# Hybrid block: gated linear attention, state-space scan and feed-forward network

A Trainium2 kernel in Tile, and a series of changes to it. Each change is traced through the code, then its result is given.

The kernel projects 512 sequence tokens and 16 meta tokens through `w_in`, with each operand split into a high and a low `F32R` part, and feeds four attention heads, eight state-space blocks and the gates. Most dense projections run as entries of `dense`, one per `slot()`, and the main loop interleaves them with the blocks' `turns`, `kernels`, `scan` and `output` and with the heads' steps. TensorE writes PSUM tiles from `bank()`, VectorE and ScalarE evacuate them, and DMAs pass intermediates through DRAM tiles such as `ud`, `kpad` and `bd`. Slot releases are tracked per tile. A tile that shares a tag takes a slot at its first write; where no slot is free, it waits until an earlier tile's accesses are done.

## The inputs

The reference program's inputs, by name, type and shape:

~~~text
x: float32 [1, 512, 1024]
meta_tokens: float32 [16, 1024]
g_mix_pre: float32 [1, 1024]
w_in: float32 [1, 1024, 6160]
w_gate_up: float32 [1, 16, 512]
b_gate: float32 [1, 512]
gla_norm_g: float32 [1, 4, 256]
w_o_gla: float32 [1, 1024, 1024]
a_re: float32 [1, 64, 64]
a_im: float32 [1, 64, 64]
log_step: float32 [1, 64]
b_re: float32 [1, 64, 64, 16]
b_im: float32 [1, 64, 64, 16]
c_re: float32 [1, 64, 16, 64]
c_im: float32 [1, 64, 16, 64]
d_skip: float32 [1, 1024]
w_glu: float32 [1, 1024, 2048]
b_glu: float32 [1, 2048]
w_out: float32 [1, 1024, 1024]
g_mix_post: float32 [1, 1024]
g_ffn_pre: float32 [1, 1024]
w_ff1: float32 [1, 1024, 4096]
w_ff2: float32 [1, 4096, 1024]
g_ffn_post: float32 [1, 1024]
~~~

## The kernel

This version passes the check below. Parts that the changes do not touch are left out, as marked.

~~~python
from contextlib import ExitStack
from itertools import zip_longest
import concourse.bass as bass
import concourse.tile as tile
from concourse import mybir
from concourse._compat import with_exitstack
from concourse.masks import make_identity
F32 = mybir.dt.float32
F32R = mybir.dt.float32r
I32 = mybir.dt.int32
AF = mybir.ActivationFunctionType
ALU = mybir.AluOpType
PSUM = bass.MemoryType.PSUM
DRAM = bass.MemoryType.DRAM
P = 128
D = 1024
KT = D // P
SEQ = 512
NM = 16
NT = NM + SEQ
HALVES = ((0, 256), (256, NT))
TT = SEQ // P
HEADS = 4
DK = 128
DV = 256
DFF = 4096
MF = DFF // P
EPS = 1e-6
LINE = 64
LEAD = 32
TAIL = 56
TAU = 16.0
CH = 64
T8 = 8
NCK = NT // T8
NST = NCK - 1
GRP = 64
NST_N = 64
HG = 16
GB = 8
NBLK = GRP // GB
C_Q, C_K, C_V, C_R, C_A, C_U, C_ZG, C_ZS = 0, 512, 1024, 2048, 3072, 3088, 4112, 5136
@with_exitstack
def hybrid_block(ctx: ExitStack, tc: tile.TileContext, io, out: bass.AP):
    nc = tc.nc
    V, S, G = nc.vector, nc.scalar, nc.gpsimd
# ... lines 47 to 49 left out
        def matmul(*args, **kw):
            ins = nc.tensor.matmul(*args, **kw)
            return tc.keep_in_program_order(ins) if pinned[0] else ins
        @staticmethod
        def transpose(*args, **kw):
            ins = nc.tensor.transpose(*args, **kw)
            return tc.keep_in_program_order(ins) if pinned[0] else ins
# ... lines 57 to 59 left out
        def __init__(self, engine):
            self.engine = engine
        def __getattr__(self, name):
            return lambda *args, **kw: tc.keep_in_program_order(getattr(self.engine, name)(*args, **kw))
    def mk(pool, shape, dt=F32, tag=None, **kw):
        count[0] += 1
        name = f"{tag or 'x'}_{count[0]}"
        size = 1
        for n in shape[1:]:
            size *= n
        if pool not in lined or size % LINE == 0:
            return pool.tile(shape, dt, tag=tag or name, name=name, **kw)
        t = pool.tile([shape[0], -(-size // LINE) * LINE], dt, tag=tag or name, name=name, **kw)[:, :size]
        if len(shape) == 2:
            return t
        dims = " ".join("abcd"[: len(shape) - 1])
        return t.rearrange(f"p ({dims}) -> p {dims}", **dict(zip("abcd", shape[1:])))
    def f32(t):
        return t.bitcast(F32)
    def pool(name, bufs=1, space=None, stack=None, side="left", padded=False):
# ... lines 80 to 82 left out
        made = (stack or ctx).enter_context(tc.tile_pool(name=name, bufs=bufs, **kw))
# ... lines 84 to 91 left out
    cst.tile([P, LEAD], F32, tag="lead", name="lead")
    pool("top", side="right").tile([P, TAIL], F32, tag="tail", name="tail")
# ... lines 94 to 104 left out
    V_GN, V_BGLU, V_BGATE, V_D = 0, 8, 24, 28
    f8 = vecs[:, 36:44]
    s0, inv0, k0 = (vecs[:, c : c + TT] for c in (44, 48, 52))
    def bank(tag="sm"):
        return mk(ps_mm if tag == "mm" else ps_sm, [P, 512], tag=tag)
# ... lines 110 to 132 left out
    def split_hi(dst, src, scale=1.0):
        return S.activation(dst, src, AF.Copy, scale=scale)
# ... lines 135 to 146 left out
    def split_w(raw):
        hi = split_w_hi(raw)
        return hi, split_w_lo(raw, hi)
    def load_w(src):
        return [split_w(raw_w(src[:, c : c + P])[1]) for c in range(0, src.shape[1], P)]
    def mm3(ps, whi, wlo, xhi, xlo, kt, within=None):
# ... lines 153 to 158 left out
        return last
    def feat_tile(w, xh, xl, c0, c1, ps, m=P, kt=KT, within=None):
        hi, lo = w
        return mm3(ps, lambda k: hi[:, k, :m], lambda k: lo[:, k, :m], lambda k: xh[:, k, c0:c1], lambda k: xl[:, k, c0:c1], kt, within)
    def turned_tokens(src, n, q, tag):
# ... lines 164 to 166 left out
        return pv[:, :, :n]
    def transpose_tokens(src, n, hi, lo, col, tag="mm"):
        for q in range(2):
            pv = turned_tokens(src, n, q, tag)
            dst = slice(4 * q, 4 * q + 4)
            split_hi(hi[:, dst, col : col + n], pv)
            V.tensor_sub(lo[:, dst, col : col + n], pv, f32(hi)[:, dst, col : col + n])
    def cmul(pl, orr, oi, ar, ai, br, bi, shape, tag, eng=V, bufs=1):
        ta = mk(pl, shape, tag=tag + "a", bufs=bufs)
        tb = mk(pl, shape, tag=tag + "b", bufs=bufs)
# ... lines 177 to 201 left out
    px = pool("px", stack=s1, padded=True)
    pinned[0] = True
    xh, xl = (mk(px, [P, KT, LINE + SEQ], F32R, tag=t)[:, :, :NT] for t in ("xh", "xl"))
    w_in = io["w_in"][0]
    sg = ExitStack()
    pg = pool("pg", stack=sg)
    ud = mk(dr, [NBLK, GB, HG, T8, NCK], tag="ud")
    scale_rows = []
    def u_took(ps, ut, q, raw=False):
        a = HALVES[q][0]
        src = ps.rearrange("p (c s) -> p s c", s=T8)
        first, n = NM // T8, 32
        parts = [(first + a // T8, 0, n)]
        if q:
            parts.append((0, n, first))
        for to, c, n in parts:
            dst, got = ut[:, :, to : to + n], src[:, :, c : c + n]
            if raw:
                V.tensor_mul(dst, got, scale_rows[0][:, :, to : to + n])
            else:
                S.copy(dst, got)
    def u_half(w, ut, q):
        a, b = HALVES[q]
        ps = bank("mm")
        feat_tile(w, xh, xl, a, b, ps[:, : b - a])
        u_took(ps, ut, q)
    def u_out(blk, ut):
        nc.gpsimd.dma_start(ud[blk].rearrange("g h s c -> (g h) s c"), ut)
    def u_tile(shape=[P, T8, NCK]):
        return mk(pg, shape, tag="ut", bufs=3)
    Lr = mk(p5, [P, 9, GRP], tag="Lr")
    Li = mk(p5, [P, 9, GRP], tag="Li")
    CA = mk(p5, [P, GRP, HG], tag="CA")
    CB = mk(p5, [P, GRP, HG], tag="CB")
    BA = mk(p5, [P, GRP, HG], tag="BA")
# ... lines 237 to 241 left out
    N = 64
    ab = mk(qc, [P, 3, N], tag="ab")
    tri = mk(pg, [P, TT, P], I32, tag="tri")
    def scratch():
        return mk(pg, [P, TT, P], tag="sc0", bufs=1)
# ... lines 247 to 252 left out
    MAGIC = 12582912.0
    class Noted:
        def __init__(self):
            self.ops = []
        def __getattr__(self, name):
            return lambda *args, **kw: self.ops.append(lambda: getattr(V, name)(*args, **kw))
    def sc2(o, i, a, b, op0, op1):
        N_.tensor_scalar(o, i, a, b, op0=op0, op1=op1)
    def fma(o, i, a, c):
        N_.scalar_tensor_tensor(o, i, a, c, op0=ALU.mult, op1=ALU.add)
# ... lines 263 to 278 left out
    def noted(go):
        nonlocal N_
        N_ = Noted()
        go()
        return N_.ops
    def in_turn(*lists):
        return [op for ops in zip_longest(*lists) for op in ops if op]
    N_ = None
# ... lines 287 to 352 left out
    def products():
        N_.tensor_mul(mag, are, dt)
        N_.tensor_mul(th, aim, dt)
# ... lines 356 to 374 left out
    def behind():
        return tc.issue_after(loaded.ins) if loaded else ExitStack()
    def first_w(queue, i, k, n):
        return queue.dma_start(raws[i][:, k : k + n], w_in[k * P : (k + n) * P, C_U + i * P : C_U + (i + 1) * P].rearrange("(k p) n -> p k n", p=P))
# ... lines 379 to 388 left out
    idle = bank()
    def busy(n, cols=256):
        for _ in range(n):
            PE.matmul(idle[:, :cols], ones[:, :P], ones[:, :cols], start=True, stop=True)
# ... lines 393 to 424 left out
    V, S = InOrder(nc.vector), InOrder(nc.scalar)
# ... lines 426 to 432 left out
    def squared(i):
        xt, n = xts[i]
        S.activation(xt[:n], xt[:n], AF.Square, accum_out=ss[:n, i : i + 1])
# ... lines 436 to 446 left out
    def spread(q):
        ps = bank()
        for j, i in enumerate(range(3 * q, 3 * q + 2) if not q else range(2, TT + 1)):
            n = xts[i][1]
            PE.matmul(ps[:, j * P : j * P + n], rs[:n, i : i + 1].to_broadcast([n, P]), ident[:n, :n], start=True, stop=True)
        return ps
    def rows_of(q, ps):
        a, b = HALVES[q]
        S.copy(rows[:, a:b], ps[:, : b - a])
        src = ps.rearrange("p (c s) -> p s c", s=T8)
        S.copy(rowp[:, :, 2 + a // T8 : 34 + a // T8], src[:, :, :32])
        if q:
            S.copy(rowp[:, :, :2], src[:, :, 32:34])
    def scaled(q, ks):
        cols = slice(*HALVES[q])
        for k in ks:
            V.scalar_tensor_tensor(xT[:, k, cols], xT[:, k, cols], g8[:, k : k + 1], rows[:, cols], op0=ALU.mult, op1=ALU.mult)
    def high(q, ks):
        cols = slice(*HALVES[q])
        for k in ks:
            S.copy(xh[:, k, cols], xT[:, k, cols])
    def low(q, ks):
        cols = slice(*HALVES[q])
        for k in ks:
            kk = slice(k, k + 2)
            V.tensor_sub(xl[:, kk, cols], xT[:, kk, cols], f32(xh)[:, kk, cols])
    def raw_product(w, q, ps, within=None):
        a, b = HALVES[q]
        feat_tile(w, rh, rl, a, b, ps[:, : b - a], within=within)
    def side_by_side(ws, q, pss):
        a, b = HALVES[q]
        for k in range(KT):
            for (hi, lo), ps in zip(ws, pss):
                for i, (w, t) in enumerate(((hi, rh), (hi, rl), (lo, rh))):
                    PE.matmul(ps[:, : b - a], w[:, k], t[:, k, a:b], start=(k == 0 and i == 0), stop=(k == KT - 1 and i == 2))
    def split_part(w, raw, kk):
        split_hi(w[0][:, kk], raw[:, kk])
        V.tensor_sub(w[1][:, kk], raw[:, kk], f32(w[0])[:, kk])
    uts = [u_tile() for _ in range(3)] + [mk(qc, [P, T8, NCK], tag=f"ut{i}") for i in (3, 4)]
    busy(5)
    w0, w1 = (tuple(mk(wp, [P, KT, P], F32R, tag=t, bufs=3) for t in ("whi", "wlo")) for _ in range(2))
    for k in range(KT):
        taken_raw(k, 0)
        for w, raw in zip((w0, w1), raws):
            if k in (0, 2):
                split_part(w, raw, slice(k, k + 2))
            elif k == 4:
                split_part(w, raw, slice(k, KT))
# ... lines 495 to 517 left out
    scaled(0, range(4, 6))
    rooted(slice(2, TT + 1))
    scaled(0, range(6, 8))
    high(0, range(0, 4))
# ... lines 522 to 533 left out
    raw_product(w4, 0, last[4])
    for k in range(0, KT, 2):
        scaled(1, (k, k + 1))
        high(1, (k, k + 1))
        if k:
            low(1, (k - 2,))
    low(1, (KT - 2,))
    last[5] = bank()
    raw_product(w4, 1, last[5])
    wa = mk(pg, [P, KT, 32], F32R, tag="wa")
    S.activation(wa[:, :, :16], wraw, AF.Copy)
    V.tensor_sub(wa[:, :, 16:], wraw, f32(wa)[:, :, :16])
    def late_take(i, q):
        ps = pair2[:, 256 * (i - 2) : 256 * (i - 1)] if q == 0 and i < 4 else {(0, 1): last[0], (1, 1): last[1], (2, 1): last[2], (3, 1): last[3], (4, 0): last[4], (4, 1): last[5]}[i, q]
        u_took(ps, uts[i], q, True)
        if q:
            u_out(i, uts[i])
# ... lines 551 to 567 left out
    STACK = ((0, 32), (32, 64), (64, 96))
    wgr = mk(pga, [96, 512], F32R, tag="wgr")
    alow = mk(pga, [96, NT], F32R, tag="alow")
    def gate_weights():
        split_hi(wgr, wgu)
        V.tensor_sub(wgr[64:], wgu[64:], f32(wgr)[64:])
    def low_rank():
        for a, b in HALVES:
# ... lines 576 to 582 left out
            V.tensor_sub(alow[l0:l1, a:b], ps[:32], f32(alow)[h0:h1, a:b])
    ga = mk(pga, [P, HEADS, NT], tag="ga")
    mn = mk(pga, [P, HEADS, NT], tag="mn")
    bd = mk(dr, [HEADS, P, NT], tag="bd")
    nbg = mk(pga, [P, HEADS], tag="nbg")
    S.activation(nbg, vecs[:, V_BGATE : V_BGATE + HEADS], AF.Copy, scale=-1.0)
    def gate_up(h):
        for a, b in HALVES:
            ps = bank()[:, : b - a]
            PE.matmul(ps, wgr[:, h * P : (h + 1) * P], alow[:, a:b], start=True, stop=True)
            bg = vecs[:, V_BGATE + h : V_BGATE + h + 1]
            S.activation(ga[:, h, a:b], ps, AF.Abs, bias=bg)
            S.activation(mn[:, h, a:b], ps, AF.Relu, bias=nbg[:, h : h + 1], scale=-1.0)
    def decay_logs():
        S.activation(ga, ga, AF.Exp, scale=-1.0)
        S.activation(ga, ga, AF.Ln, bias=1.0)
    def decay_sums(h):
        b2 = mk(pga, [P, NT], tag="b2", bufs=2)
        for c in range(0, NT, P):
            cc = slice(c, min(c + P, NT))
            V.tensor_tensor_scan(b2[:, cc], mn[:, h, cc], ga[:, h, cc], 0.0, op0=ALU.add, op1=ALU.add)
        nc.gpsimd.dma_start(bd[h], b2)
    zs = mk(dr, [KT, P, SEQ], tag="zsd")
    zg = mk(dr, [KT, P, SEQ], tag="zgd")
    dense, ready, at = [], {}, [0]
    AHEAD = 2
    def fetch(n):
        if n < len(dense) and n not in ready:
            ready[n] = load_w(dense[n][0])[0]
    def early_slot(before, after):
        n = at[0]
        at[0] += 1
        raw = raws[7] if n == 0 else raw_w(dense[n + AHEAD][0])[1]
        hi = split_w_hi(raw)
# ... lines 617 to 625 left out
    def slot():
        n = at[0]
        at[0] += 1
        for i in range(n, n + AHEAD + 1):
            fetch(i)
        dense[n][1](ready.pop(n))
    def cols(name, c):
        return io[name][0][:, c : c + P]
    def u_slot(m):
        def go(w):
            ut = u_tile()
            for q in range(2):
                u_half(w, ut, q)
            u_out(m, ut)
        dense.append((cols("w_in", C_U + m * P), go))
    def phases(t):
        return t.rearrange("p (c t) -> p t c", t=T8)
    def by_phase(t):
        return t.rearrange("p (t c) -> p t c", t=T8)
    kept = {}
    def gate_slot(c0, m, dst, tile_of=None):
        def go(w):
            ps = bank("mm")
            feat_tile(w, xh, xl, 0, SEQ, ps)
            t = tile_of() if tile_of else mk(po_, [P, SEQ], tag="zt", bufs=6)
            S.activation(by_phase(t), phases(ps), AF.Sigmoid)
            if tile_of:
                nc.gpsimd.dma_start(dst[m], t)
            else:
                kept[m] = t
        dense.append((cols("w_in", c0 + m * P), go))
    def early_tile():
        return mk(pg, [P, NT], tag="ut", bufs=3)[:, :SEQ]
    for m in range(5, KT):
        u_slot(m)
# ... lines 661 to 667 left out
    q5 = pool("q5", stack=st5, side="right")
    low_, high_ = slice(0, N), slice(N, P)
    bn = mk(q5, [P, 2, T8, N], tag="bn")
    zpad = mk(q5, [P, 8, 112], tag="zpad")
# ... lines 672 to 690 left out
    def powers_out():
        for i in range(2):
            nc.gpsimd.dma_start(lamd[i].rearrange("l g n -> g l n"), lam[high_, i, :T8, :])
# ... lines 694 to 709 left out
    def c_rows():
        S.activation(CA, CA, AF.Copy, scale=sgn)
    def factors():
        for half_ in (low_, high_):
            S.copy(fb[half_], nat[high_, FR : FI + 1, :])
# ... lines 715 to 726 left out
    lam0 = mk(pga, [P, 2, GB, NST_N], tag="lam0")
    def b_load(blk, dst, queue):
        gs = slice(blk * GB, (blk + 1) * GB)
        queue.dma_start(dst.rearrange("p g c n -> p (g c n)"), bard[:, gs, :].rearrange("h g n -> h (g n)").unsqueeze(0).to_broadcast([T8, HG, GB * 2 * NST_N]))
    def lam_load(blk, dst, queue):
        gs = slice(blk * GB, (blk + 1) * GB)
        for i in range(2):
# ... lines 734 to 781 left out
    class Head:
        def __init__(self, h):
            self.h = h
            self.vt = []
            dense.append((cols("w_in", C_V + h * DV), self.value))
            dense.append((cols("w_in", C_V + h * DV + P), self.value))
            dense.append((cols("w_in", C_K + h * P), self.key))
            dense.append((cols("w_in", C_Q + h * P), self.query))
        def value(self, w):
            vt = mk(pgb, [P, NT], tag="vt", bufs=2)
            for a, b in HALVES:
                ps = bank("mm")[:, : b - a]
                feat_tile(w, xh, xl, a, b, ps)
                self.taken = S.copy(vt[:, a:b], ps)
            self.vt.append(vt)
        def turn_values(self):
            self.vtok = mk(pgb, [P, TT, DV], tag="vtok", bufs=2)
            for j, vt in enumerate(self.vt):
                cc = slice(j * P, (j + 1) * P)
                ps = bank()
                for t in range(TT):
                    PE.transpose(ps[:, t * P : (t + 1) * P], vt[:, t * P : (t + 1) * P], ident)
                S.copy(self.vtok[:, :, cc], ps.rearrange("p (t c) -> p t c", t=TT))
        def decay_load(self):
            self.b2 = mk(pgb, [P, NT], tag="b2")
            nc.sync.dma_start(self.b2, bd[self.h])
        def decays(self):
            b2 = self.b2
            bm = b2[:, :SEQ].rearrange("p (c t) -> p c t", t=CH)
            bp = b2[:, :SEQ].rearrange("p (c t) -> p c t", t=P)
            def ex(shape, src, tag, scale):
                e = mk(pgb, shape, tag="e_" + tag)
                S.activation(e, src, AF.Exp, scale=scale)
                return e
            self.ex = ex
            dl = mk(pgb, [P, NT], tag="d1")
            V.tensor_sub(dl[:, :SEQ].rearrange("p (c t) -> p c t", t=P), bp, bp[:, :, P - 1 : P].to_broadcast([P, TT, P]))
            V.tensor_scalar(dl[:, SEQ:], b2[:, SEQ:], b2[:, NT - 1 : NT], None, op0=ALU.subtract)
            self.kg = ex([P, NT], dl, "gk", 1.0 / TAU)
            yield
            d1 = mk(pgb, [P, NT], tag="d1")[:, :SEQ]
            V.tensor_sub(d1.rearrange("p (c t) -> p c t", t=CH), bm, bm[:, :, 32:33].to_broadcast([P, 8, CH]))
            self.kin = ex([P, SEQ], d1, "k", 1.0 / TAU)
            self.qin = ex([P, SEQ], d1, "q", -1.0 / TAU)
            yield
            dx = mk(pgb, [P, NT], tag="d1")[:, :SEQ].rearrange("p (c t) -> p c t", t=P)
            V.tensor_sub(dx, bp, bp[:, :, 63:64].to_broadcast([P, TT, P]))
            self.kx = ex([P, TT, CH], dx[:, :, :CH], "fk", 1.0 / TAU)
            self.qx = ex([P, TT, CH], dx[:, :, CH:], "fq", -1.0 / TAU)
            self.dec = ex([P, TT], bp[:, :, P - 1], "dec", -1.0 / TAU)
        def query_decay(self):
            self.qg = self.ex([P, SEQ], self.b2[:, :SEQ], "gq", -1.0 / TAU)
        def key(self, w):
            kT = mk(pgb, [P, NT], tag="kT")
            for a, b in HALVES:
                ps = bank("mm")[:, : b - a]
                feat_tile(w, xh, xl, a, b, ps)
                S.copy(kT[:, a:b], ps)
            V.tensor_mul(self.kg, kT, self.kg)
            V.tensor_mul(self.kin, kT[:, :SEQ], self.kin)
            V.tensor_mul(self.kx, kT[:, :SEQ].rearrange("p (c t) -> p c t", t=P)[:, :, :CH], self.kx)
        def query(self, w):
            qs = DK ** -0.5
            ps = bank("mm")
            feat_tile(w, xh, xl, 0, SEQ, ps)
            V.scalar_tensor_tensor(self.qin, ps, qs, self.qin, op0=ALU.mult, op1=ALU.mult)
            V.scalar_tensor_tensor(self.qx, ps.rearrange("p (c t) -> p c t", t=P)[:, :, CH:], qs, self.qx, op0=ALU.mult, op1=ALU.mult)
            V.scalar_tensor_tensor(self.qg, ps, qs, self.qg, op0=ALU.mult, op1=ALU.mult)
        def turn_keys(self):
            kg = self.kg
            kv = metas[self.h % 2]
            self.vmeta, self.kmeta = kv[:, :DV], kv[:, DV:]
            ps = bank()
            for j, vt in enumerate(self.vt):
                PE.transpose(ps[:NM, j * P : (j + 1) * P], vt[:, SEQ:], ident)
            PE.transpose(ps[:NM, DV : DV + P], kg[:, SEQ:], ident)
            S.copy(kv[:NM], ps[:NM, : DV + P])
            S.copy(kv[32 : 32 + NM, :DV], ps[:NM, :DV])
            S.copy(kv[64 : 64 + NM, DV:], ps[:NM, DV : DV + P])
            V.tensor_sub(kv[64 : 64 + NM, :DV], ps[:NM, :DV], f32(kv)[:NM, :DV])
            V.tensor_sub(kv[32 : 32 + NM, DV:], ps[:NM, DV : DV + P], f32(kv)[:NM, DV:])
            ps = bank()
            for t in range(TT - 1):
                PE.transpose(ps[:, t * P : (t + 1) * P], kg[:, t * P : (t + 1) * P], ident)
            self.ktok = mk(pgb, [P, TT - 1, P], tag="ktok")
            S.copy(self.ktok, ps[:, : 3 * P].rearrange("p (t c) -> p t c", c=P))
        def scores(self):
            sc = scb[0]
            kin, qin, kx, qx = self.kin, self.qin, self.kx, self.qx
            ps = bank()
            pv = ps.rearrange("p (t c) -> p t c", t=TT)
            for t in range(TT):
                a, b = t * P, t * P + CH
                PE.matmul(pv[:CH, t, :CH], kin[:, a:b], qin[:, a:b], start=True, stop=True)
                PE.matmul(pv[:CH, t, CH:], kx[:, t, :], qx[:, t, :], start=True, stop=True)
                PE.matmul(pv[CH:, t, CH:], kin[:, b : b + CH], qin[:, b : b + CH], start=True, stop=True)
            V.copy_predicated(sc[:CH], tri[:CH], pv[:CH])
            V.copy_predicated(sc[CH:, :, CH:], tri[CH:, :, CH:], pv[CH:, :, CH:])
        def states(self):
            self.st = []
            for t in range(0, TT, 2):
                pst = bank().rearrange("p (t v) -> p t v", t=2)
                for i in range(t, t + 2):
                    k, v = (self.ktok[:, i - 1, :], self.vtok[:, i - 1, :]) if i else (self.kmeta, self.vmeta)
                    PE.matmul(pst[:, i % 2], k, v, start=True, stop=True)
                for i in range(t, t + 2):
                    st = mk(pgb, [P, DV], tag="st", bufs=4)
# ... lines 889 to 910 left out
        def turn_outputs(self):
            for v in range(2):
                m = 2 * self.h + v
                ps = bank()
                for t in range(TT):
                    PE.transpose(ps[:, t * P : (t + 1) * P], self.on[:, t, v * P : (v + 1) * P], ident)
                oT = mk(pgb, [P, SEQ], tag="oT", bufs=2)
                S.activation(oT, ps, AF.Copy, scale=vecs[:, V_GN + m : V_GN + m + 1])
                nc.gpsimd.dma_start(og_dram[m], oT)
    class Block:
        def __init__(self, blk):
            self.blk = blk
            self.gs = slice(blk * GB, (blk + 1) * GB)
        def loads(self, queue=nc.sync):
            self.B = mk(b5, [P, GB, 2, NST_N], tag="B")
            self.lam = mk(b5, [P, 2, GB, NST_N], tag="lam")
            b_load(self.blk, self.B, queue)
            lam_load(self.blk, self.lam, queue)
        def tables(self):
            M1 = self.M1 = mk(b5, [P, GB, 2, NST_N], tag="M1", bufs=1)
            self.M2 = mk(b5, [P, GB, 9, HG], tag="M2", bufs=2)
            B, (lr, li) = self.B, (self.lam[:, i].unsqueeze(2).to_broadcast([P, GB, 2, NST_N]) for i in range(2))
            sh = [P, GB, T8, HG]
            S.copy(self.M2[:, :, 0], CA[:, self.gs])
            lrb, lib = (L[:, 1:, self.gs].rearrange("p l g -> p g l").unsqueeze(3).to_broadcast(sh) for L in (Lr, Li))
            ca, cb = (C[:, self.gs].unsqueeze(2).to_broadcast(sh) for C in (CA, CB))
            V.tensor_mul(self.M2[:, :, 1:], ca, lrb)
            for g0 in (0, 4):
                gg = slice(g0, g0 + 4)
                ta = mk(b5, [P, 4, T8, HG], tag="mta")
                V.tensor_mul(ta, cb[:, gg], lib[:, gg])
                V.tensor_sub(self.M2[:, gg, 1:], self.M2[:, gg, 1:], ta)
                yield
            V.tensor_mul(M1, B, lr)
            yield
            V.tensor_mul(B, B, li)
            V.tensor_sub(M1[:, :, 0], M1[:, :, 0], B[:, :, 1])
            self.made = V.tensor_add(M1[:, :, 1], M1[:, :, 1], B[:, :, 0])
            yield
        def turns(self):
            S.copy(d0[:, :, 1:], prm[:, M8 - FR, self.gs].unsqueeze(2).to_broadcast([P, GB, NST - 1]))
            self.E = mk(b5, [P, 2, GB, NST], tag="E")
            S.copy(self.E[:, :, :, :9], E8[:, :, self.gs, :])
            U = self.U = mk(b5, [P, GB, NCK], tag="U", bufs=2)
            for sp in range(T8):
                nc.sync.dma_start(U[sp * HG : (sp + 1) * HG], ud[self.blk][:, :, T8 - 1 - sp, :].rearrange("g h c -> h g c"))
            for n in (8, 16, 32):
                yield
                erot(self.E, n, n, b5)
        def kernels(self):
            ps = bank()
            for j in range(GB // 2):
                for e in range(2):
                    g = 2 * j + e
                    PE.matmul(ps[32 * j : 32 * j + 32, e * P : (e + 1) * P], BA[:, self.blk * GB + 2 * j : self.blk * GB + 2 * j + 2, :].rearrange("p g h -> p (g h)"), self.M2[:, g, 0:8, :].rearrange("p l h -> p (l h)"), start=True, stop=True)
            krow = mk(b5, [P, P], tag="krow", bufs=1)
            S.copy(krow, ps[:, :P])
            V.copy_predicated(krow, odd, ps[:, P : 2 * P])
            V.scalar_tensor_tensor(krow[:, :HG], i16, vecs[:, V_D + self.blk : V_D + self.blk + 1], krow[:, :HG], op0=ALU.mult, op1=ALU.add)
            nc.gpsimd.dma_start(kpad[self.gs].rearrange("g h l -> (g h) l")[:, 112:], krow)
        def scan(self):
            M3 = self.M3 = mk(b5, [P, GB, P], tag="M3", bufs=1)
            for sp in range(T8):
                s = T8 - 1 - sp
                nc.gpsimd.dma_start(M3[sp * HG : (sp + 1) * HG], kpad[self.gs].rearrange("g h l -> h g l")[:, :, 112 - 16 * s : 240 - 16 * s])
            U, E = self.U, self.E
            v, vs = (mk(b5, [P, GB, NST], tag=t, bufs=1) for t in ("v", "vs"))
            def exchanged(src, gg):
                S.copy(vs[:64, gg], src[64:])
                S.copy(vs[64:, gg], src[:64])
            for g0 in range(0, GB, 4):
                ps = bank()
                pv = ps[:, : 4 * NST].rearrange("p (g c) -> p g c", g=4)
                for g in range(4):
                    for c in range(2):
                        PE.matmul(pv[64 * c : 64 * c + 64, g], self.M1[:, g0 + g, c, :], U[:, g0 + g, :NST], start=True, stop=True)
                gg = slice(g0, g0 + 4)
                V.tensor_mul(v[:, gg], pv, E[:, 0, gg])
                exchanged(pv, gg)
            V.tensor_mul(vs, vs, E[:, 1])
            V.tensor_add(v, v, vs)
            flat = v.rearrange("p g c -> p (g c)")
            V.tensor_tensor_scan(flat, d0.rearrange("p g c -> p (g c)"), flat, 0.0, op0=ALU.mult, op1=ALU.add)
            yield
            X = self.X = mk(b5, [P, GB, NST], tag="X", bufs=1)
            exchanged(v, slice(0, GB))
            V.tensor_mul(X, v, E[:, 0])
            V.tensor_mul(vs, vs, E[:, 1])
            V.tensor_sub(X, X, vs)
        def output(self):
            y = bank()
            yv = y.rearrange("p (j n) -> p j n", j=4)
            for j in range(4):
                for part in range(2):
                    for e in range(2):
                        g = 4 * e + j
                        if part:
                            a, b = self.X[:, g, 1:], self.M2[:, g, 1:9, :].rearrange("p l h -> p (l h)")
                        else:
                            a, b = self.U[:, g, 2:], self.M3[:, g, :]
                        PE.matmul(yv[64 * e : 64 * e + 64, j], a, b, start=(part == 0), stop=(part == 1))
            q = mk(pq, [P, SEQ], tag="q", bufs=1)
            S.activation(q, y, AF.Square, scale=0.044715**0.5)
            V.scalar_tensor_tensor(q, q, 1.0, y, op0=ALU.add, op1=ALU.mult)
            S.activation(q, q, AF.Sigmoid, scale=1.5957691216057308)
            self.q = mk(pq, [P, T8, 4, HG], tag="qt", bufs=1)
            V.tensor_mul(self.q.rearrange("p t j h -> p j t h"), q.rearrange("p (j t h) -> p j t h", j=4, t=T8), yv.rearrange("p j (t h) -> p j t h", t=T8))
        def turn_output(self, last=False):
            ps = bank()
            for i in range(4):
                PE.transpose(ps[:, i * P : (i + 1) * P], self.q[:, 2 * i : 2 * i + 2].rearrange("p t j h -> p (t j h)"), ident)
            if last:
                self.qT = mk(pq, [P, SEQ], tag="qT", bufs=1)
                pv = ps.rearrange("p (i e c) -> p e i c", e=2, c=CH)
                for t in range(2):
                    for e in range(2):
                        dst = self.qT[64 * e : 64 * e + 64].rearrange("p (i t c) -> p t i c", t=2, c=CH)[:, t]
                        (S.copy if t == e else V.tensor_copy)(dst, pv[64 * t : 64 * t + 64, e])
                return
            qT = mk(pq, [P, 4, 2, CH], tag="qT", bufs=1)
            S.copy(qT.rearrange("p i e c -> p (i e c)"), ps)
            for t in range(2):
                for e in range(2):
                    dst = qd[self.blk][64 * e : 64 * e + 64].rearrange("p (i t c) -> p t i c", t=2, c=CH)[:, t]
                    nc.gpsimd.dma_start(dst, qT[64 * t : 64 * t + 64, :, e])
    def r_slot(m):
        def go(w):
            ps = bank("mm")
            feat_tile(w, xh, xl, 0, SEQ, ps)
            o = mk(po_, [P, SEQ], tag="ro", bufs=4)
            nc.sync.dma_start(o, og_dram[m])
            sg_ = mk(po_, [P, SEQ], tag="rs", bufs=2)
            S.activation(sg_, ps, AF.Sigmoid)
            V.tensor_mul(sg_, sg_, ps)
            V.tensor_mul(sg_, sg_, o)
            split_hi(ogh[:, m], sg_)
            V.tensor_sub(ogl[:, m], sg_, f32(ogh)[:, m])
        dense.append((cols("w_in", C_R + m * P), go))
    def o_slot(m):
        def go(w):
            ps = bank("mm")
            feat_tile(w, ogh, ogl, 0, SEQ, ps)
            if m in kept:
                zt = kept.pop(m)
            else:
                zt = mk(po_, [P, SEQ], tag="zt", bufs=6)
                nc.sync.dma_start(zt, zg[m])
            V.tensor_mul(by_phase(zt), by_phase(zt), phases(ps))
            nc.gpsimd.dma_start(td[m], zt)
# ... lines 1060 to 1083 left out
    NS = 80
    metas = [mk(pgb, [NS, DV + P], F32R, tag=f"meta{i}") for i in range(2)]
    for t in metas:
        S.copy(t, scb[0][:NS].rearrange("p a b -> p (a b)")[:, : DV + P])
    def first_block():
        blk, this, following = blocks[0], heads[0], blocks[1].tables()
        this.decay_load()
        slot()
        decays = this.decays()
        next(decays)
        next(turned)
        next(decays)
        next(turned)
        blk.kernels()
        list(decays)
        blocks[1].loads(S)
        list(turned)
        slot()
        next(following)
        next(following)
        steps = blk.scan()
        next(steps)
        this.query_decay()
        slot()
        next(steps, None)
        this.turn_values()
        next(following)
        slot()
        this.turn_keys()
        next(following)
        slot()
        this.scores()
        this.states()
    first_block()
    V, S = nc.vector, nc.scalar
    for b, blk in enumerate(blocks):
        if not b:
            continue
        this = heads[b] if b < HEADS else None
        last = heads[b - 1] if 0 < b <= HEADS else None
        with tc.issue_after(heads[0].held.ins):
            list(blk.turns())
        following = iter(())
        if b + 1 < NBLK:
            following = blocks[b + 1].tables()
        slot()
        blk.kernels()
        blocks[b - 1].output()
        if this:
            this.decay_load()
            with tc.issue_after(this.taken.ins), tc.issue_after(heads[0].held.ins):
                list(this.decays())
        slot()
        list(blk.scan())
        if b + 1 < NBLK:
            blocks[b + 1].loads()
        if last:
            last.outputs()
        if this:
            with tc.issue_after(this.taken.ins):
                this.query_decay()
        next(following, None)
        if b < NBLK - 1:
            slot()
        if this:
            this.turn_values()
        next(following, None)
        slot()
        if this:
            this.turn_keys()
        if last:
            last.turn_outputs()
        if b == HEADS:
            sgb.close()
            sg.close()
            so = ExitStack()
            po_ = pool("po", stack=so, padded=True)
            ogh = mk(po_, [P, KT, SEQ], F32R, tag="ogh")
            ogl = mk(po_, [P, KT, SEQ], F32R, tag="ogl")
        next(following, None)
        if b < NBLK - 1:
            slot()
        if this:
            this.scores()
            this.states()
        blocks[b - 1].turn_output()
        next(following, None)
    slot()
    blocks[-1].output()
    slot()
    blocks[-1].turn_output(last=True)
    while at[0] < len(dense):
        slot()
    so.close()
# ... lines 1178 to 1180 left out
    HT = SEQ // 2
    A11, A12, A22, S2, S3, S4, S1 = range(7)
    ORDER = (A11, A12, S1, S2, S4, S3, A22)
# ... lines 1184 to 1189 left out
    def b_slot():
        return [mk(pw, [P, 4, 512], F32R, tag=t, bufs=3) for t in ("bh", "bl")]
# ... lines 1192 to 1210 left out
    def split_to(hi, lo, src):
        return split_hi(hi, src), V.tensor_sub(lo, src, f32(hi))
# ... lines 1213 to 1216 left out
    def out_weights(j, raw):
        w11, w12, w21, w22 = (raw[k][:, n : n + 512] for k in range(2) for n in (0, 512))
        def piece(dt=F32):
            return mk(pgl, [P, SEQ], dt, tag="qi", bufs=4)
        def apart(i, src):
            parts = piece(F32R), piece(F32R)
            split_to(*parts, src)
            for dst, part in zip(tdr[i], parts):
                nc.gpsimd.dma_start(dst[j], part)
        def again(k):
            if j < 3:
                raw_[k] = out_load(j + 1, k)
# ... lines 1229 to 1300 left out
    def squares(pl, acc, i, src):
        junk = mk(pl, [P, 512], tag="junk", bufs=2)
        return S.activation(junk, src, AF.Square, accum_out=acc[:, i : i + 1])
    def sums(pl, tag, bufs=2):
        return mk(pl, [P, 2], tag=tag + "acc", bufs=bufs)
# ... lines 1306 to 1315 left out
    Zo = [bank() for _ in range(2)]
    def out_product(acc, i, b, t, first=False):
        ts_ = slice(t * P, (t + 1) * P)
        for k in range(4):
# ... lines 1320 to 1326 left out
    def later_hi(b, jj):
        (hi, lo), raws = b
        split_hi(hi[:, 2 * jj : 2 * jj + 2], raws[jj])
# ... lines 1330 to 1341 left out
    def row_tile():
        return f32(mk(pw, [P, 4, HT], F32R, tag="aq", bufs=14)).rearrange("p a b -> p (a b)")
# ... lines 1344 to 1347 left out
    def rows_scaled(t):
        S.activation(xts_[t], xts_[t], AF.Copy, scale=s0[:, t : t + 1])
    def half_of(t, n):
        return rows_[t][:, sides[n]]
    def sq(t, n, i, src=None):
        squares(pt, accs[t], i, half_of(t, n) if src is None else src)
    def scaled_by(t, n, src=None):
        V.tensor_mul(half_of(t, n), half_of(t, n) if src is None else src, gpost[:, sides[n]])
# ... lines 1356 to 1375 left out
    def turn_rows(t):
        turned_[t] = [turned_tokens(rows_[t], P, q, "sm") for q in range(2)]
    def turn_hi(t, q):
        for k in range(4 * q, 4 * q + 4):
            S.activation(hh[:, k, t * P : (t + 1) * P], turned_[t][q][:, k % 4], AF.Copy, scale=f8[:, k : k + 1])
# ... lines 1381 to 1405 left out
    V, S = InOrder(nc.vector), InOrder(nc.scalar)
# ... lines 1407 to 1503 left out
    EARLY = 4
# ... lines 1505 to 1514 left out
    V, S = nc.vector, nc.scalar
# ... lines 1516 to 1519 left out
    NJ = MF // 2
    s1 = mk(pff, [P, NJ, HT], tag="s1")
    td2 = mk(dr, [4, NJ, P, 512], tag="t2d")
    def quarters(jj):
        fv = f[:, 4 * jj : 4 * jj + 4].rearrange("p (j k) t -> p k j t", k=2)
        return fv[:, 0, :, :HT], fv[:, 1, :, :HT], fv[:, 0, :, HT:], fv[:, 1, :, HT:]
# ... lines 1526 to 1568 left out
    X, Y, Z = ([bank(tag) for _ in range(2)] for tag in ("sm", "sm", "mm"))
    later = []
    def operands(a, b, jj):
# ... lines 1572 to 1582 left out
        return ah, al, bh, bl
    def step(acc, t, ops, first, last):
        ah, al, bh, bl = ops
        ts_ = slice(t * P, (t + 1) * P)
        for q in range(2):
            for i, (a, b) in enumerate(((ah, bh), (ah, bl), (al, bh))):
                PE.matmul(acc[t], a[:, q, ts_], b[:, q, :], start=first and q == 0 and i == 0, stop=last and q == 1 and i == 2, skip_group_check=True)
    def b_of(k, n):
        return lambda jj: w2.rearrange("(j k p) n -> k p j n", k=2, p=P)[k, :, 2 * jj : 2 * jj + 2, n * 512 : (n + 1) * 512]
    def t_of(i):
        return lambda jj: td2[i - 1, 2 * jj : 2 * jj + 2].rearrange("j p n -> p j n")
    def a_of(i):
        return lambda jj: quarters(jj)[i]
    def s1_of(jj):
        return s1[:, 2 * jj : 2 * jj + 2]
    def product(acc, a, b, first, beside=None, last=False, closes=False):
        held = []
        for jj in range(NJ // 2):
# ... lines 1601 to 1609 left out
    def take(dst, acc):
        for t in range(2):
            S.copy(dst[t], acc[t])
    def to_s2(jj):
        a11 = quarters(jj)[0]
        V.tensor_sub(a11, s1_of(jj), a11)
    def to_s4(jj):
        a11, a12 = quarters(jj)[:2]
        V.tensor_sub(a12, a12, a11)
    left, right = slice(0, 512), slice(512, D)
    sm = [mk(po_, [P, 2], tag=f"ffacc{t}") for t in range(TT)]
    def half(t, n, src):
        ns = slice(n * 512, (n + 1) * 512)
        squares(po_, sm[t], 1 - n, src)
        V.tensor_mul(cs_[t][:, ns], src, gff[:, ns])
# ... lines 1625 to 1639 left out
    def store(t):
        rs = row_scale(po_, sm[t], "ff", (heps[:, t : t + 1], hhalf[:, t : t + 1]))
        for n in range(2):
            ns = slice(n * 512, (n + 1) * 512)
            V.scalar_tensor_tensor(cs_[t][:, ns], cs_[t][:, ns], rs, hts[t][:, ns], op0=ALU.mult, op1=ALU.add)
            for i, queue in enumerate((nc.sync, nc.scalar if t == 3 else nc.gpsimd)):
                queue.dma_start(out[0].rearrange("(c t) d -> t c d", t=T8)[2 * t + i, :, ns], cs_[t][i * CH : (i + 1) * CH, ns])
# ... lines 1647 to 1657 left out
    for t in range(2):
        V.tensor_add(cs_[t][:, left], cs_[t][:, left], Z[t])
    product(X, a_of(2), t_of(3), False, to_s4)
    take([c[:, right] for c in cs_[2:]], X)
    for t in range(2):
        V.tensor_add(cs_[2 + t][:, right], cs_[2 + t][:, right], p5[t])
        half(2 + t, 1, cs_[2 + t][:, right])
        half(t, 0, cs_[t][:, left])
    product(Y, a_of(1), b_of(1, 1), False, closes=True)
    for t in range(2):
        V.tensor_add(cs_[t][:, right], cs_[t][:, right], Y[t])
        half(t, 1, cs_[t][:, right])
        store(t)
    held = product(X, a_of(3), t_of(4), False, last=True)
    for t in range(2):
        for i, ops in enumerate(held):
            step(X, t, ops, False, i == len(held) - 1)
        half(2 + t, 0, X[t])
        store(2 + t)
def laid_out(np, given):
    a = {name: np.asarray(given[name]) for name in _INS + _LAID}
    ar, ai, br, bi, cr, ci = (a[name][0] for name in ("a_re", "a_im", "b_re", "b_im", "c_re", "c_im"))
    step = np.broadcast_to(a["log_step"][0], (64, 64))
    rows = {"vecs": np.concatenate([a[n][0].reshape(-1, P) for n in ("gla_norm_g", "b_glu", "b_gate", "d_skip", "g_ffn_pre")]).T}
    rows["a_step"] = np.stack([np.concatenate([m.T, m]) for m in (ar, ai)] + [np.concatenate([step, step.T])], axis=1)
    rows["b_rows"] = np.stack([m.reshape(64, 64, 2, 8).transpose(2, 0, 3, 1).reshape(P, 8, 64) for m in (br, bi)], axis=1)
    bt = [m.transpose(1, 0, 2).reshape(64, 1024) for m in (br, bi)]
    ct = [m.transpose(2, 0, 1).reshape(64, 1024) for m in (cr, ci)]
    for name, (one, two) in (("b_cols", bt), ("c_cols", ct)):
        rows[name] = np.stack([np.concatenate([one, two]), np.concatenate([two, one])])
    tokens = np.concatenate([a["x"][0], a["meta_tokens"]]).T.reshape(8, P, NT).transpose(1, 0, 2)
    rows["x_cols0"], rows["x_cols1"] = tokens[:, :, :256], tokens[:, :, 256:]
    rows["w_gates"] = np.concatenate([a["w_gate_up"][0]] * 6)
    rows["g_cols"] = a["g_mix_pre"][0].reshape(8, P).T
    return {**{name: a[name] for name in _INS}, **rows}
_LAID = ["g_mix_pre", "g_ffn_pre", "w_gate_up", "gla_norm_g", "b_glu", "b_gate", "d_skip", "a_re", "a_im", "log_step", "b_re", "b_im", "c_re", "c_im"]
_INS = [
    "x", "meta_tokens", "w_in", "w_o_gla", "w_glu", "w_out", "g_mix_post", "w_ff1", "w_ff2", "g_ffn_post",
]
_OUTS = [((1, SEQ, D), "float32")]
def kernel(**inputs):
# ... lines 1699 to 1703 left out
    for name, a in laid_out(np, inputs).items():
        a = np.ascontiguousarray(a)
        arrays[f"in_{name}_dram"] = a
        io[name] = nc.dram_tensor(f"in_{name}_dram", a.shape, mybir.dt.from_np(a.dtype), kind="ExternalInput").ap()
    shape, dtype = _OUTS[0]
    res = nc.dram_tensor("out_0_dram", shape, mybir.dt.from_np(np.dtype(dtype)), kind="ExternalOutput").ap()
# ... lines 1710 to 1714 left out
~~~

## The check

Each version is built for the chip and then run in the instruction-level simulator with its race detector on. The run must end, and the outputs must be finite and agree with the reference within bounds. A version can fail by a data race (a PSUM bank conflict among them), a semaphore race, a deadlock, NaN or inf, wrong values, a read of memory that it has not written, or a refusal by the build. The simulator fills memory that was never written with NaN and refuses most reads of bytes that still belong to an earlier tile. Tile gives a tile its slot at its first write; tiles of one tag take their slots in the order in which the code first writes them, while other ready work may be reordered; a deadlock over slots is found when the kernel is built.

## Change 1, to the kernel above

~~~diff
--- before.py
+++ after.py
@@ -646,7 +646,7 @@
     def gate_slot(c0, m, dst, tile_of=None):
         def go(w):
             ps = bank("mm")
-            feat_tile(w, xh, xl, 0, SEQ, ps)
+            feat_tile(w, xh, xl, NM, NT, ps)
             t = tile_of() if tile_of else mk(po_, [P, SEQ], tag="zt", bufs=6)
             S.activation(by_phase(t), phases(ps), AF.Sigmoid)
             if tile_of:
@@ -788,7 +788,7 @@
             dense.append((cols("w_in", C_K + h * P), self.key))
             dense.append((cols("w_in", C_Q + h * P), self.query))
         def value(self, w):
-            vt = mk(pgb, [P, NT], tag="vt", bufs=2)
+            vt = mk(pgb, [P, LINE + SEQ], tag="vt", bufs=2)[:, LINE - NM :]
             for a, b in HALVES:
                 ps = bank("mm")[:, : b - a]
                 feat_tile(w, xh, xl, a, b, ps)
~~~

The change makes `gate_slot` multiply columns `NM` to `NT` of `xh` and `xl` instead of 0 to `SEQ`, and makes `vt` the last `NT` columns of a tile `LINE + SEQ` wide. Two things are to be checked: whether columns `NM:NT` of `xh` and `xl` hold the 512 sequence tokens in order, and whether the `vt` view covers every column that `turn_values` and `turn_keys` read.

`laid_out` joins `a["x"][0]` before `a["meta_tokens"]`, and `high` and `low` write `xh` and `xl` in the same `HALVES` columns that they read from `xT`. Columns 0 to 511 are therefore the sequence and 512 to 527 the meta tokens. `turn_keys` agrees, since it takes its 16 meta columns from `vt[:, SEQ:]`. The slice `NM:NT` is in bounds and 512 wide, but column `j` of the bank receives token `j + 16` for `j` below 496, and the last 16 columns receive meta tokens.

The `vt` tile has 576 columns and its view starts at 48, which leaves 528. `value` fills both halves, `turn_values` reads columns 0 to 511 and `turn_keys` reads 512 to 527, so this place holds.

The shifted sigmoids go through `by_phase(t)` to `kept[m]`, or by DMA to `dst[m]`. `o_slot` pops those in `kept` and multiplies them by a product over `ogh` columns 0 to `SEQ`, which `r_slot` filled in true token order. Each token is gated by the projection of another token, so the output values are wrong.

Verdict: it gives wrong values.

Result: the version gave wrong values.

~~~text
output 0 (1, 512, 1024): relative error 4.023e-01 (under 2e-2 is asked for); farthest at (0, 425, 271): 3.309471607208252 for -0.1611100435256958
~~~

## Change 2, to the kernel above

This one passes the check and is taken as given; some later changes start from it.

~~~diff
--- before.py
+++ after.py
@@ -968,11 +968,12 @@
             V.copy_predicated(krow, odd, ps[:, P : 2 * P])
             V.scalar_tensor_tensor(krow[:, :HG], i16, vecs[:, V_D + self.blk : V_D + self.blk + 1], krow[:, :HG], op0=ALU.mult, op1=ALU.add)
             nc.gpsimd.dma_start(kpad[self.gs].rearrange("g h l -> (g h) l")[:, 112:], krow)
-        def scan(self):
+        def kernel_loads(self):
             M3 = self.M3 = mk(b5, [P, GB, P], tag="M3", bufs=1)
             for sp in range(T8):
                 s = T8 - 1 - sp
                 nc.gpsimd.dma_start(M3[sp * HG : (sp + 1) * HG], kpad[self.gs].rearrange("g h l -> h g l")[:, :, 112 - 16 * s : 240 - 16 * s])
+        def scan(self):
             U, E = self.U, self.E
             v, vs = (mk(b5, [P, GB, NST], tag=t, bufs=1) for t in ("v", "vs"))
             def exchanged(src, gg):
@@ -987,6 +988,7 @@
                 gg = slice(g0, g0 + 4)
                 V.tensor_mul(v[:, gg], pv, E[:, 0, gg])
                 exchanged(pv, gg)
+            yield
             V.tensor_mul(vs, vs, E[:, 1])
             V.tensor_add(v, v, vs)
             flat = v.rearrange("p g c -> p (g c)")
@@ -1101,7 +1103,9 @@
         slot()
         next(following)
         next(following)
+        blk.kernel_loads()
         steps = blk.scan()
+        next(steps)
         next(steps)
         this.query_decay()
         slot()
@@ -1121,20 +1125,25 @@
             continue
         this = heads[b] if b < HEADS else None
         last = heads[b - 1] if 0 < b <= HEADS else None
-        with tc.issue_after(heads[0].held.ins):
-            list(blk.turns())
+        if b == 1:
+            with tc.issue_after(heads[0].held.ins):
+                list(blk.turns())
         following = iter(())
         if b + 1 < NBLK:
             following = blocks[b + 1].tables()
         slot()
         blk.kernels()
+        steps = blk.scan()
+        if b > 1:
+            next(steps)
         blocks[b - 1].output()
+        blk.kernel_loads()
         if this:
             this.decay_load()
             with tc.issue_after(this.taken.ins), tc.issue_after(heads[0].held.ins):
                 list(this.decays())
         slot()
-        list(blk.scan())
+        list(steps)
         if b + 1 < NBLK:
             blocks[b + 1].loads()
         if last:
@@ -1153,6 +1162,8 @@
             this.turn_keys()
         if last:
             last.turn_outputs()
+        if b + 1 < NBLK:
+            list(blocks[b + 1].turns())
         if b == HEADS:
             sgb.close()
             sg.close()
@@ -1674,6 +1685,29 @@
             step(X, t, ops, False, i == len(held) - 1)
         half(2 + t, 0, X[t])
         store(2 + t)
+    unread = [bank("mm") for _ in range(2)]
+    _, _, mv, st = held[-1]
+    mvf, stf = (t.rearrange("p a b -> p (a b)") for t in (mv, st))
+    idr = mk(po_, [P, P], F32R, tag="idr")
+    V.tensor_copy(idr, ident)
+    def forms(n, parts, columns, rows=128, at=0, apart=False, cast=None, turn=False):
+        w = P // parts
+        for i in range(n):
+            for c in range(parts):
+                base = P * (i % 8) + w * c
+                weights, moving = stf[:rows, base : base + w], mvf[:rows, at : at + columns]
+                out = unread[c % 2 if apart else 0][w * c : w * c + w, :columns]
+                if cast:
+                    weights, moving = cast(weights), cast(moving)
+                if turn:
+                    moving = ident if cast else idr
+                    PE.matmul(out if cast else out.bitcast(F32R), weights, moving, is_transpose=True, start=True, stop=True)
+                else:
+                    PE.matmul(out, weights, moving, start=True, stop=True)
+    pinned[0] = True
+    forms(8, 1, 512)
+    seen = mk(po_, [P, 512], tag="seen")
+    V.tensor_copy(seen, unread[0])
 def laid_out(np, given):
     a = {name: np.asarray(given[name]) for name in _INS + _LAID}
     ar, ai, br, bi, cr, ci = (a[name][0] for name in ("a_re", "a_im", "b_re", "b_im", "c_re", "c_im"))
~~~

## Change 3, on top of change 2

~~~diff
--- before.py
+++ after.py
@@ -1143,7 +1143,7 @@
             with tc.issue_after(this.taken.ins), tc.issue_after(heads[0].held.ins):
                 list(this.decays())
         slot()
-        list(steps)
+        list(blk.scan())
         if b + 1 < NBLK:
             blocks[b + 1].loads()
         if last:
~~~

The change finishes each later block's scan with a fresh `blk.scan()` instead of the generator `steps`, which for `b > 1` has already run to its first yield. Two things are to be checked: whether the second `v` and `vs` can take their single slots after the abandoned first pair, and whether `M1`, `U` and `E` still hold block `b`'s values when the scan restarts.

`v` and `vs` have `bufs=1`. For `b > 1`, `next(steps)` writes the first pair with `V.tensor_mul(v[:, gg], pv, E[:, 0, gg])` and `exchanged(pv, gg)`, and stops at the yield before any line reads them. Only the generator's local names hold that pair, so these writers are its last accesses. When they finish, both slots are free, and the second pair takes them at its first write in the fresh `blk.scan()`. For `b == 1` the generator `steps` was never started, so there is one pair.

`M1` of block `b + 1` is written at the third `next(following, None)`, and all four of those calls follow the scan. `blocks[b + 1].turns()`, which writes the next `U`, `E` and `d0`, also stands after the scan. Between the two starts come `output`, `kernel_loads`, the head's decays and `slot()`, and none of them writes block `b`'s tables.

The restart repeats the same products in two new `sm` banks, read before the yield. `d0` is consumed and `X` written only in the second run, and `M3` is loaded once, outside `scan`. The results are unchanged.

Verdict: it passes the check.

Result: the version passed the check.

## Change 4, to the kernel above

~~~diff
--- before.py
+++ after.py
@@ -537,7 +537,9 @@
         high(1, (k, k + 1))
         if k:
             low(1, (k - 2,))
+    S.copy(xh[:, :, :NM], xT[:, :, SEQ:])
     low(1, (KT - 2,))
+    V.tensor_sub(xl[:, :, :NM], xT[:, :, SEQ:], f32(xh)[:, :, :NM])
     last[5] = bank()
     raw_product(w4, 1, last[5])
     wa = mk(pg, [P, KT, 32], F32R, tag="wa")
@@ -598,8 +600,8 @@
         S.activation(ga, ga, AF.Ln, bias=1.0)
     def decay_sums(h):
         b2 = mk(pga, [P, NT], tag="b2", bufs=2)
-        for c in range(0, NT, P):
-            cc = slice(c, min(c + P, NT))
+        for c in range(NM - P, NT, P):
+            cc = slice(max(c, 0), c + P)
             V.tensor_tensor_scan(b2[:, cc], mn[:, h, cc], ga[:, h, cc], 0.0, op0=ALU.add, op1=ALU.add)
         nc.gpsimd.dma_start(bd[h], b2)
     zs = mk(dr, [KT, P, SEQ], tag="zsd")
@@ -646,7 +648,7 @@
     def gate_slot(c0, m, dst, tile_of=None):
         def go(w):
             ps = bank("mm")
-            feat_tile(w, xh, xl, 0, SEQ, ps)
+            feat_tile(w, xh, xl, NM, NT, ps)
             t = tile_of() if tile_of else mk(po_, [P, SEQ], tag="zt", bufs=6)
             S.activation(by_phase(t), phases(ps), AF.Sigmoid)
             if tile_of:
@@ -788,7 +790,7 @@
             dense.append((cols("w_in", C_K + h * P), self.key))
             dense.append((cols("w_in", C_Q + h * P), self.query))
         def value(self, w):
-            vt = mk(pgb, [P, NT], tag="vt", bufs=2)
+            vt = mk(pgb, [P, LINE + SEQ], tag="vt", bufs=2)[:, LINE - NM :]
             for a, b in HALVES:
                 ps = bank("mm")[:, : b - a]
                 feat_tile(w, xh, xl, a, b, ps)
@@ -800,24 +802,26 @@
                 cc = slice(j * P, (j + 1) * P)
                 ps = bank()
                 for t in range(TT):
-                    PE.transpose(ps[:, t * P : (t + 1) * P], vt[:, t * P : (t + 1) * P], ident)
+                    PE.transpose(ps[:, t * P : (t + 1) * P], vt[:, NM + t * P : NM + (t + 1) * P], ident)
                 S.copy(self.vtok[:, :, cc], ps.rearrange("p (t c) -> p t c", t=TT))
         def decay_load(self):
             self.b2 = mk(pgb, [P, NT], tag="b2")
             nc.sync.dma_start(self.b2, bd[self.h])
         def decays(self):
             b2 = self.b2
-            bm = b2[:, :SEQ].rearrange("p (c t) -> p c t", t=CH)
-            bp = b2[:, :SEQ].rearrange("p (c t) -> p c t", t=P)
+            bm = b2[:, NM:].rearrange("p (c t) -> p c t", t=CH)
+            bp = b2[:, NM:].rearrange("p (c t) -> p c t", t=P)
             def ex(shape, src, tag, scale):
                 e = mk(pgb, shape, tag="e_" + tag)
+                if shape[1] > NT:
+                    e = e[:, LINE - NM :]
                 S.activation(e, src, AF.Exp, scale=scale)
                 return e
             self.ex = ex
             dl = mk(pgb, [P, NT], tag="d1")
-            V.tensor_sub(dl[:, :SEQ].rearrange("p (c t) -> p c t", t=P), bp, bp[:, :, P - 1 : P].to_broadcast([P, TT, P]))
-            V.tensor_scalar(dl[:, SEQ:], b2[:, SEQ:], b2[:, NT - 1 : NT], None, op0=ALU.subtract)
-            self.kg = ex([P, NT], dl, "gk", 1.0 / TAU)
+            V.tensor_sub(dl[:, NM:].rearrange("p (c t) -> p c t", t=P), bp, bp[:, :, P - 1 : P].to_broadcast([P, TT, P]))
+            V.tensor_scalar(dl[:, :NM], b2[:, :NM], b2[:, NM - 1 : NM], None, op0=ALU.subtract)
+            self.kg = ex([P, LINE + SEQ], dl, "gk", 1.0 / TAU)
             yield
             d1 = mk(pgb, [P, NT], tag="d1")[:, :SEQ]
             V.tensor_sub(d1.rearrange("p (c t) -> p c t", t=CH), bm, bm[:, :, 32:33].to_broadcast([P, 8, CH]))
@@ -830,7 +834,7 @@
             self.qx = ex([P, TT, CH], dx[:, :, CH:], "fq", -1.0 / TAU)
             self.dec = ex([P, TT], bp[:, :, P - 1], "dec", -1.0 / TAU)
         def query_decay(self):
-            self.qg = self.ex([P, SEQ], self.b2[:, :SEQ], "gq", -1.0 / TAU)
+            self.qg = self.ex([P, SEQ], self.b2[:, NM:], "gq", -1.0 / TAU)
         def key(self, w):
             kT = mk(pgb, [P, NT], tag="kT")
             for a, b in HALVES:
@@ -838,12 +842,12 @@
                 feat_tile(w, xh, xl, a, b, ps)
                 S.copy(kT[:, a:b], ps)
             V.tensor_mul(self.kg, kT, self.kg)
-            V.tensor_mul(self.kin, kT[:, :SEQ], self.kin)
-            V.tensor_mul(self.kx, kT[:, :SEQ].rearrange("p (c t) -> p c t", t=P)[:, :, :CH], self.kx)
+            V.tensor_mul(self.kin, kT[:, NM:], self.kin)
+            V.tensor_mul(self.kx, kT[:, NM:].rearrange("p (c t) -> p c t", t=P)[:, :, :CH], self.kx)
         def query(self, w):
             qs = DK ** -0.5
             ps = bank("mm")
-            feat_tile(w, xh, xl, 0, SEQ, ps)
+            feat_tile(w, xh, xl, NM, NT, ps)
             V.scalar_tensor_tensor(self.qin, ps, qs, self.qin, op0=ALU.mult, op1=ALU.mult)
             V.scalar_tensor_tensor(self.qx, ps.rearrange("p (c t) -> p c t", t=P)[:, :, CH:], qs, self.qx, op0=ALU.mult, op1=ALU.mult)
             V.scalar_tensor_tensor(self.qg, ps, qs, self.qg, op0=ALU.mult, op1=ALU.mult)
@@ -853,8 +857,8 @@
             self.vmeta, self.kmeta = kv[:, :DV], kv[:, DV:]
             ps = bank()
             for j, vt in enumerate(self.vt):
-                PE.transpose(ps[:NM, j * P : (j + 1) * P], vt[:, SEQ:], ident)
-            PE.transpose(ps[:NM, DV : DV + P], kg[:, SEQ:], ident)
+                PE.transpose(ps[:NM, j * P : (j + 1) * P], vt[:, :NM], ident)
+            PE.transpose(ps[:NM, DV : DV + P], kg[:, :NM], ident)
             S.copy(kv[:NM], ps[:NM, : DV + P])
             S.copy(kv[32 : 32 + NM, :DV], ps[:NM, :DV])
             S.copy(kv[64 : 64 + NM, DV:], ps[:NM, DV : DV + P])
@@ -862,7 +866,7 @@
             V.tensor_sub(kv[32 : 32 + NM, DV:], ps[:NM, DV : DV + P], f32(kv)[:NM, DV:])
             ps = bank()
             for t in range(TT - 1):
-                PE.transpose(ps[:, t * P : (t + 1) * P], kg[:, t * P : (t + 1) * P], ident)
+                PE.transpose(ps[:, t * P : (t + 1) * P], kg[:, NM + t * P : NM + (t + 1) * P], ident)
             self.ktok = mk(pgb, [P, TT - 1, P], tag="ktok")
             S.copy(self.ktok, ps[:, : 3 * P].rearrange("p (t c) -> p t c", c=P))
         def scores(self):
@@ -1036,7 +1040,7 @@
     def r_slot(m):
         def go(w):
             ps = bank("mm")
-            feat_tile(w, xh, xl, 0, SEQ, ps)
+            feat_tile(w, xh, xl, NM, NT, ps)
             o = mk(po_, [P, SEQ], tag="ro", bufs=4)
             nc.sync.dma_start(o, og_dram[m])
             sg_ = mk(po_, [P, SEQ], tag="rs", bufs=2)
~~~

The change copies the meta columns of `xT` into the first `NM` columns of `xh` and `xl`, and moves the gate, head and decay code to meta-first indexing. Two things are to be checked: whether columns `NM:NT` of `xh` and `xl` then hold all 512 sequence tokens in order, and whether the columns `u_half` reads through `HALVES` keep the order that `u_took` assumes.

`high` still copies `xT[:, k, cols]` to `xh[:, k, cols]` with one `cols` on both sides, and `low` fills `xl` in the same way. `laid_out` puts `a["x"][0]` before the meta tokens, so these lines place token `j` in column `j` and the meta tokens in 512 to 527. The new copies put meta tokens over columns 0 to 15 and move nothing else. Columns `NM:NT` then hold tokens 16 to 511 followed by 16 meta tokens; tokens 0 to 15 are in no column. `gate_slot`, `query` and `r_slot` each take token `j + 16` for token `j` below 496, and meta tokens for the rest.

`u_half` reads columns 0 to 255 and 256 to 527. With `first` equal to 2, `u_took` sends the first half's chunks 0 and 1, columns 0 to 15, to chunks 2 and 3 of `ut`, the places of tokens 0 to 15. Those columns are now meta tokens, and the second half's chunks 32 and 33 give meta tokens to chunks 0 and 1 again.

The fill of `xh` stands before every `slot()` that reads it. Attention, gates and the later state-space blocks compute wrong values.

Verdict: it gives wrong values.

Result: the version gave wrong values.

~~~text
output 0 (1, 512, 1024): relative error 8.934e-01 (under 2e-2 is asked for); farthest at (0, 283, 491): 5.249447822570801 for -2.222656488418579
~~~

## Change 5, on top of change 2

~~~diff
--- before.py
+++ after.py
@@ -1125,9 +1125,8 @@
             continue
         this = heads[b] if b < HEADS else None
         last = heads[b - 1] if 0 < b <= HEADS else None
-        if b == 1:
-            with tc.issue_after(heads[0].held.ins):
-                list(blk.turns())
+        with tc.issue_after(heads[0].held.ins):
+            list(blk.turns())
         following = iter(())
         if b + 1 < NBLK:
             following = blocks[b + 1].tables()
~~~

The change runs `blk.turns()` at the top of every iteration past `b == 0` again, while the call to `blocks[b + 1].turns()` near the end of each iteration stays. Two things are to be checked: whether each `U` written can get one of two slots before `blocks[b - 1].output()` has read its own, and whether the `sm` banks of `scan` and `output` can be first written in code order.

`U` has two slots. When iteration `b - 1` ends, block `b - 1`'s `U` and the first `U` of block `b` hold them; block `b - 2`'s was read by its `output` earlier in that iteration. For `b > 1` the `turns` at the top of iteration `b` make a second `U` and rebind `self.U`. The first one has its eight `nc.sync.dma_start` writers and no reader, because `scan` and `output` run after the rebinding. Its slot comes free when those DMAs finish, and the second `U` takes it while block `b - 1`'s stays in place. `E` is rebuilt and `d0` refilled with block `b`'s own values before its scan reads them.

`next(steps)` first writes two `sm` banks, and `y` of `blocks[b - 1].output()` comes after them. The two banks need `M1` and the second `U`, and that `U` waits only for the dead one. `V.tensor_mul(v[:, gg], pv, E[:, 0, gg])` and `exchanged(pv, gg)` empty both banks before the yield. Nothing in this chain waits for `output`, so code order can be kept and no circle closes.

Verdict: it passes the check.

Result: the version passed the check.

## Change 6, to the kernel above

~~~diff
--- before.py
+++ after.py
@@ -968,11 +968,12 @@
             V.copy_predicated(krow, odd, ps[:, P : 2 * P])
             V.scalar_tensor_tensor(krow[:, :HG], i16, vecs[:, V_D + self.blk : V_D + self.blk + 1], krow[:, :HG], op0=ALU.mult, op1=ALU.add)
             nc.gpsimd.dma_start(kpad[self.gs].rearrange("g h l -> (g h) l")[:, 112:], krow)
-        def scan(self):
+        def kernel_loads(self):
             M3 = self.M3 = mk(b5, [P, GB, P], tag="M3", bufs=1)
             for sp in range(T8):
                 s = T8 - 1 - sp
                 nc.gpsimd.dma_start(M3[sp * HG : (sp + 1) * HG], kpad[self.gs].rearrange("g h l -> h g l")[:, :, 112 - 16 * s : 240 - 16 * s])
+        def scan(self):
             U, E = self.U, self.E
             v, vs = (mk(b5, [P, GB, NST], tag=t, bufs=1) for t in ("v", "vs"))
             def exchanged(src, gg):
@@ -987,6 +988,7 @@
                 gg = slice(g0, g0 + 4)
                 V.tensor_mul(v[:, gg], pv, E[:, 0, gg])
                 exchanged(pv, gg)
+            yield
             V.tensor_mul(vs, vs, E[:, 1])
             V.tensor_add(v, v, vs)
             flat = v.rearrange("p g c -> p (g c)")
@@ -1101,7 +1103,9 @@
         slot()
         next(following)
         next(following)
+        blk.kernel_loads()
         steps = blk.scan()
+        next(steps)
         next(steps)
         this.query_decay()
         slot()
@@ -1121,20 +1125,25 @@
             continue
         this = heads[b] if b < HEADS else None
         last = heads[b - 1] if 0 < b <= HEADS else None
-        with tc.issue_after(heads[0].held.ins):
-            list(blk.turns())
+        if b == 1:
+            with tc.issue_after(heads[0].held.ins):
+                list(blk.turns())
         following = iter(())
         if b + 1 < NBLK:
             following = blocks[b + 1].tables()
         slot()
         blk.kernels()
+        steps = blk.scan()
+        if b > 1:
+            next(steps)
         blocks[b - 1].output()
+        blk.kernel_loads()
         if this:
             this.decay_load()
             with tc.issue_after(this.taken.ins), tc.issue_after(heads[0].held.ins):
                 list(this.decays())
         slot()
-        list(blk.scan())
+        list(steps)
         if b + 1 < NBLK:
             blocks[b + 1].loads()
         if last:
@@ -1153,6 +1162,8 @@
             this.turn_keys()
         if last:
             last.turn_outputs()
+        if b + 1 < NBLK:
+            list(blocks[b + 1].turns())
         if b == HEADS:
             sgb.close()
             sg.close()
~~~

The change splits `kernel_loads` from `scan`, adds a yield, begins a block's scan before the previous block's `output`, and runs the next block's `turns` near the end of each iteration. Two things are to be checked: whether `U` for block `b+1` finds a slot among two without waiting on later work, and whether `M3` and `X` of block `b-1` are read by `output` before being rewritten.

`U` has `bufs=2`. In iteration `b`, `blocks[b - 1].output()` reads the older `U`, and `blocks[b + 1].turns()` stands after it, so the new `U` waits only for earlier code while block `b`'s holds the other slot. `turns` also refills `d0`, whose reader, block `b`'s `tensor_tensor_scan`, has been passed in `list(steps)`. The `ud` rows of blocks 5 to 7 come from the first three entries of `dense`, which `early_slot` runs before `first_block` and so before any early `turns`.

`M3` and `X` have one slot each. `blk.kernel_loads()` comes after `blocks[b - 1].output()`, so its DMAs are held until that output's matmuls have read the old `M3`. The early `next(steps)` stops at the added yield, having written, of the `b5` tiles, only `v` and `vs`; `X` is written after the second yield, in `list(steps)`, again behind `output`.

`first_block` calls `next(steps)` twice and `next(steps, None)` once, which covers three parts. Both `sm` banks of a scan are read before its first yield, so `y` in `output` is never blocked by a half-finished scan. Every reader gets its own block's data.

Verdict: it passes the check.

Result: the version passed the check.
